# A change to a kernel

A Trainium2 kernel in Tile. Each change is traced through the code before it is run; then its result is given, and at the end why.

## The inputs

From the reference program:

~~~python
D_MODEL = 1024
BATCH = 1
SEQ = 512
DEPTH = 1
MEM_LEN = 256
CONV_W = D_MODEL
CONV_K = 3
SB_HEADS = 8
SB_HEAD_DIM = 128
SB_W = SB_HEADS * SB_HEAD_DIM
Q_BLOCK = 128
X_HEADS = 4
X_HEAD_DIM = D_MODEL // X_HEADS
D_FF = 2816
RMS_EPS = 1e-6
PROJ_SIZES = (CONV_W, CONV_W, CONV_W, SB_W, SB_W, SB_W, D_MODEL, D_MODEL)
kernel_name = 'hybrid_conv_stickbreak_macaron_layer'
_drawn_inputs = setup_inputs
def setup_inputs(seed: int = 0) -> dict:
    key = jax.random.key(seed)
    ks = jax.random.split(key, 21)
    f32 = jnp.float32
    def dense(k, shape):
        return jax.random.normal(k, shape, f32) * (shape[0] ** -0.5)
    def gain(k):
        return 1.0 + 0.01 * jax.random.normal(k, (D_MODEL,), f32)
    return {
        'x': jax.random.normal(ks[0], (BATCH, SEQ, D_MODEL), f32),
        'mem': jax.random.normal(ks[1], (BATCH, MEM_LEN, D_MODEL), f32),
        'g_ffn1': gain(ks[2]),
        'w_ffn1_gu': dense(ks[3], (D_MODEL, 2 * D_FF)),
        'w_ffn1_down': dense(ks[4], (D_FF, D_MODEL)),
        'g_mix': gain(ks[5]),
        'w_in': dense(ks[6], (D_MODEL, sum(PROJ_SIZES))),
        'b_gate': 0.01 * jax.random.normal(ks[7], (2 * D_MODEL,), f32),
        'conv_w': jax.random.normal(ks[8], (CONV_K, CONV_W), f32) * (CONV_K ** -0.5),
        'w_conv_out': dense(ks[9], (CONV_W, D_MODEL)),
        'w_attn_out': dense(ks[10], (SB_W, D_MODEL)),
        'w_o': dense(ks[11], (D_MODEL, D_MODEL)),
        'g_cross': gain(ks[12]),
        'g_mem': gain(ks[13]),
        'w_cq': dense(ks[14], (D_MODEL, D_MODEL)),
        'w_ckv': dense(ks[15], (D_MODEL, 2 * D_MODEL)),
        'w_co': dense(ks[16], (D_MODEL, D_MODEL)),
        'g_ffn2': gain(ks[17]),
        'w_ffn2_gu': dense(ks[18], (D_MODEL, 2 * D_FF)),
        'w_ffn2_down': dense(ks[19], (D_FF, D_MODEL)),
        'g_final': gain(ks[20]),
    }
def setup_inputs(seed=0):
    import zlib
    import numpy as np
    out = dict(_drawn_inputs(seed))
    spreads = {}
    factors = {'g_ffn1': 8.0,
     'g_mix': 6.147,
     'b_gate': 33.378,
     'g_cross': 64.0,
     'g_mem': 64.0,
     'g_ffn2': 64.0,
     'g_final': 34.837}
    for name, (base, spread) in spreads.items():
        noise = np.random.default_rng([zlib.crc32(name.encode()), seed]).standard_normal(out[name].shape)
        drawn = base * np.exp(spread * noise) if base else spread * noise
        out[name] = __import__('jax').numpy.asarray(drawn.astype(out[name].dtype))
    for name, factor in factors.items():
        out[name] = (out[name] * factor).astype(out[name].dtype)
    return out
~~~

## The kernel

This version passes the check below. Parts that the changes do not touch are left out, as marked.

~~~python
from contextlib import ExitStack, contextmanager
import concourse.bass as bass
import concourse.tile as tile
from concourse import mybir
from concourse._compat import with_exitstack
from concourse.masks import make_identity
F32 = mybir.dt.float32
F32R = mybir.dt.float32r
I32 = mybir.dt.int32
AF = mybir.ActivationFunctionType
ALU = mybir.AluOpType
AX = mybir.AxisListType
P = 128
S = 512
D = 1024
KC = D // P
M = 256
FF = 2816
FC = FF // P
HEADS = 8
XH = 4
EPS = 1e-6
G_FFN1, G_MIX, G_CROSS, G_MEM, G_FFN2 = (8 * i for i in range(5))
B_GC, B_GS = 40, 48
CW = 56
NCONST = 80
# ... lines 27 to 39 left out
WIDE = 1408
AHEAD = 2
UNITS_AHEAD, LOADS_AHEAD = 4, 5
@with_exitstack
def layer_kernel(ctx, tc, xt, xr, memt, consts, g_final, w_gu1, w_dn1, w_dt1, w_qk, w_v, w_cx, w_cb, w_gate,
                 w_mix, w_o, w_ck, w_cv, w_cq, w_co, w_gu2, w_dn2, w_dt2, out):
    nc = tc.nc
    cpool = ctx.enter_context(tc.tile_pool(name="cpool", bufs=1))
# ... lines 48 to 54 stand in the diff
            for name, n in bufs.items():
                pools[name] = s.enter_context(tc.tile_pool(name=nm(name), bufs=n, reuse_waits="tile"))
            yield
    names = {}
# ... lines 59 to 66 stand in the diff
        return psum.tile(list(shape), F32, tag="ps", name=nm("ps"))
    def zbank():
        return psum.tile([P, S], F32, tag="ps", name=nm("z"))
    cst = cpool.tile([P, NCONST], F32, name="cst")
    def col(base, i):
        return cst[:, base + i:base + i + 1]
    ident = cpool.tile([P, P], F32, name="ident")
    ones = cpool.tile([P, P], F32, name="ones")
    nc.gpsimd.memset(ones, 1.0)
# ... lines 76 to 78 left out
    for _ in range(8):
        nc.tensor.matmul(warm[:, :P], ones, ones, start=True, stop=True)
    make_identity(nc, ident)
    def mul(out_, a, b):
        nc.vector.tensor_tensor(out=out_, in0=a, in1=b, op=ALU.mult)
    def split_hi(hi, src, scale=None):
        if scale is None:
            nc.scalar.activation(hi, src, AF.Copy)
        else:
            nc.scalar.activation(hi, src, AF.Copy, scale=scale)
    def split_lo(lo, src, hi, scale=None):
        if scale is None:
            nc.vector.tensor_tensor(out=lo, in0=src, in1=hi.bitcast(F32), op=ALU.subtract)
# ... lines 92 to 100 stand in the diff
    def split_narrow(src, scale=None):
        t = act_tile(F32R)
        hi, lo = t[:, :M], t[:, M:]
        split_hi(hi, src, scale)
        split_lo(lo, src, hi, scale)
        return hi, lo
    def split_some(src, c):
        hi = act_tile(F32R)
        lo = act_tile(F32R)
# ... lines 110 to 112 left out
    def mm3(ps, wh, wl, xh, xl, first, last, **kw):
        nc.tensor.matmul(ps, wh, xh, start=first, stop=False, **kw)
        nc.tensor.matmul(ps, wh, xl, start=False, stop=False, **kw)
        nc.tensor.matmul(ps, wl, xh, start=False, stop=last, **kw)
    prog = []
    def step(fn, block=None, half=0, width=P):
        prog.append((fn, block, half, width))
    def run():
        order = [n for n, s in enumerate(prog) if s[1] is not None]
        blocks = []
        for n in order:
            if not any(b is prog[n][1] for b in blocks):
                blocks.append(prog[n][1])
# ... lines 126 to 146 stand in the diff
            while ready < min(want, len(order)):
                prepare(order[ready])
                ready += 1
            if block is None:
                fn()
            else:
                fn(*parts.pop(n))
                used += 1
        prog.clear()
    held = []
    def evacuate(fn):
        if held:
            held.append(fn)
        else:
            fn()
# ... lines 162 to 166 left out
        for fn in fns:
            fn()
    def tile_step(block, half, xs, evac, n=S, k0=0, ktot=KC, box=None):
        box = {} if box is None else box
        def fn(hi, lo):
            nk = hi.shape[1]
            if k0 == 0:
                box["ps"] = bank((P, n))
            ps = box["ps"]
            for k in range(nk):
                mm3(ps, hi[:, k, :], lo[:, k, :], *xs[k0 + k], k0 + k == 0, k0 + k == ktot - 1)
            if k0 + nk == ktot:
                evacuate(lambda: evac(ps))
        step(fn, block, half)
    def rows_steps(blocks, xs, ntok, evac):
        ps = {}
        for q in range(4):
            def fn(hi, lo, q=q):
                for t in range(ntok):
                    if q == 0:
                        ps[t] = bank()
                    c = slice(t * P, (t + 1) * P)
                    for k in range(2):
                        kk = 2 * q + k
                        xh, xl = xs[kk]
                        nc.tensor.matmul(ps[t], xh[:, c], hi[:, k, :], start=kk == 0, stop=False)
                        nc.tensor.matmul(ps[t], xh[:, c], lo[:, k, :], start=False, stop=False)
                        nc.tensor.matmul(ps[t], xl[:, c], hi[:, k, :], start=False, stop=kk == KC - 1)
                    if q == 3:
# ... lines 196 to 205 stand in the diff
            sq = self.square(h)
            if self.acc is None:
                self.acc = sq
            else:
                nc.vector.tensor_tensor(out=self.acc, in0=self.acc, in1=sq, op=ALU.add)
        def reduce(self, last=None):
            nt = self.n // P
            ps = zbank()
            parts = [self.acc] if last is None else [self.acc, last]
            for part in parts:
                for t in range(nt):
                    nc.tensor.matmul(ps[:, t:t + 1], part[:, t * P:(t + 1) * P], ones[:, 0:1],
                                     start=part is self.acc and t == 0, stop=part is parts[-1],
                                     skip_group_check=True)
            self.newton(ps[:, :nt])
        def newton(self, sums):
            nt = self.n // P
            v = spool.tile([P, nt], F32, tag="nv", name=nm("nv"))
            nc.vector.tensor_scalar(out=v, in0=sums, scalar1=1.0 / D, scalar2=EPS, op0=ALU.mult, op1=ALU.add)
            yi = spool.tile([P, nt], I32, tag="nyi", name=nm("nyi"))
            nc.vector.tensor_scalar(out=yi, in0=v.bitcast(I32), scalar1=1, scalar2=None,
                                    op0=ALU.logical_shift_right)
            y0 = spool.tile([P, nt], I32, tag="ny0", name=nm("ny0"))
            nc.vector.tensor_scalar(out=y0, in0=yi, scalar1=-1.0, scalar2=float(0x5F3759DF),
                                    op0=ALU.mult, op1=ALU.add)
            y = y0.bitcast(F32)
            for _ in range(3):
                a = spool.tile([P, nt], F32, tag="na", name=nm("na"))
                nc.vector.scalar_tensor_tensor(out=a, in0=y, scalar=-0.5, in1=y, op0=ALU.mult, op1=ALU.mult)
                b = spool.tile([P, nt], F32, tag="nb", name=nm("nb"))
                nc.vector.tensor_tensor(out=b, in0=a, in1=v, op=ALU.mult)
                y2 = spool.tile([P, nt], F32, tag="ny", name=nm("ny"), bufs=8)
                nc.vector.scalar_tensor_tensor(out=y2, in0=b, scalar=1.5, in1=y, op0=ALU.add, op1=ALU.mult)
                y = y2
            self.cols = y
        def diagonal(self):
            self.dg = act_tile(F32R), act_tile(F32R)
            for t in range(self.n // P):
                hi, lo = (d[:, t * P:(t + 1) * P] for d in self.dg)
# ... lines 245 to 261 left out
    class Unit:
        def __init__(self, fn, need=-1):
            self.fn, self.need, self.parts = fn, need, None
    class Plan:
        def __init__(self):
            self.steps, self.units, self.loads, self.loaded = [], [], [], 0
        def step(self, fn):
            self.steps.append((fn, None))
# ... lines 270 to 275 left out
        def start_loads(self, upto):
            while self.loaded < min(upto, len(self.loads)):
                self.loads[self.loaded]()
                self.loaded += 1
        def run(self):
            made = 0
            place = {id(u): n for n, u in enumerate(self.units)}
            for fn, last in self.steps:
                if last is not None:
                    while made < min(place[id(last)] + 1 + UNITS_AHEAD, len(self.units)):
                        x = self.units[made]
                        self.start_loads(x.need + 1 + LOADS_AHEAD)
                        x.parts = x.fn()
                        made += 1
# ... lines 290 to 302 stand in the diff
        EARLY = {1: ("x1", 1), 2: ("x2", None), 5: ("x1", "x3", "x1"), 3: ("x3", 1), 6: ("x1", "x1", "x2"),
                 7: ("x3", None), 4: ("x2", None)}
        LATE = {**EARLY, 2: ("x2", "x2", "x1"), 6: ("x1", None), 4: ("x1", None)}
        DMA_ONLY = {**EARLY, 5: ("x1", 2), 6: ("x1", 3), 4: ("x1", None)}
        def unit(self, i, u):
            tiles = [x for x in self.chain[i] if isinstance(x, str)]
            return self.plan.unit(lambda: self.make(i, u), max(self.at[x, u] for x in tiles))
# ... lines 310 to 317 stand in the diff
            if len(then) == 2:
                src, dst = (self.t[k, u] for k in then)
                nc.vector.tensor_tensor(out=dst, in0=dst, in1=src, op=ALU.add)
            elif then[0] is not None:
                nc.gpsimd.dma_start(out=x, in_=self.src[u][then[0]], accum_op=ALU.add)
            return [(hi[:, j:j + self.n], lo[:, j:j + self.n]) for j in range(0, m, self.n)]
    def mm_strassen(ps, sides, units, first, last, **kw):
        parts = [x for u in units for x in u.parts]
        for k, ((ah, al), (bh, bl)) in enumerate(zip(sides, parts)):
# ... lines 327 to 372 stand in the diff
            def evac(i, t, ps):
                t2 = t + 2
                plus, minus = ([c[:, x:x + 1] for x in range(4)] for c in (r.cols, negr))
                if i == 1:
                    copy(("g", t), ps, plus[t])
# ... lines 378 to 384 left out
                elif i == 6:
                    fused(a["u", t], ps, minus[t])
                    mul(a["g", t], a["g", t], a.pop(("u", t)))
                elif i == 7:
                    fused(a["u", t2], ps, minus[t2])
                elif i == 4:
                    copy(("g", t2), ps, plus[t2], AF.Silu)
# ... lines 392 to 398 stand in the diff
                    nc.tensor.transpose(out=ps[:, n * P:(n + 1) * P], in_=a["g", t][:, chunk * P:(chunk + 1) * P],
                                        identity=ident)
                nc.scalar.activation(e[:, 2 * c:2 * c + 2, :].rearrange("p k c -> p (k c)"), ps, AF.Copy)
            nc.vector.tensor_tensor(out=e[:, 4:7:2, :], in0=e[:, 1:4:2, :],
                                    in1=e[:, 0:1, :].to_broadcast([P, 2, 256]), op=ALU.subtract)
            nc.vector.tensor_tensor(out=e[:, 5, :], in0=e[:, 6, :], in1=e[:, 1, :], op=ALU.add)
            nc.vector.tensor_tensor(out=e[:, 7, :], in0=e[:, 5, :], in1=e[:, 2, :], op=ALU.subtract)
            nc.gpsimd.dma_start(out=spilled[:, :, place, :], in_=e[:, 1:, :])
        place, late, row = 0, None, 0
        for b, (_, n) in enumerate(BLOCKS):
# ... lines 409 to 415 stand in the diff
                    w.load(x, u)
# ... lines 417 to 424 stand in the diff
                if opens:
                    banks[name] = bank((P, n))
                ps = banks[name]
                sides = [tuple(x[:, k * 256 + t * P:k * 256 + (t + 1) * P] for x in parts[i]) for k in range(4)]
                mm_strassen(ps, sides, us, opens, True, skip_group_check=not opens)
                evac(i, t, ps)
            for p, i in enumerate(UP):
                if p in turns:
                    plan.step(turns[p])
                if b == 0:
                    plan.unit(lambda i=i: make_side(i), -1)
                us = [w.unit(i, u) for u in range(units)]
                for t in range(2):
                    plan.steps.append((lambda i=i, us=us, t=t, banks=banks, n=n, evac=evac:
                                       product(i, us, t, banks, n, evac), us[-1]))
            m = n // P // 2
            late = [lambda a=a, j=j, m=m, p=place + j: turn(a, j, m, p) for j in range(m)]
            place += m
        for job in late:
# ... lines 444 to 456 stand in the diff
                box["raw"] = side_tile(F32)[:, :m * 256]
                nc.sync.dma_start(out=box["raw"], in_=spilled[:, SIDE.index(i), a:a + m, :].rearrange("p n c -> p (n c)"))
            def make():
                sign = -1.0 if i == 6 else None
                hi, lo = (side_tile(F32R)[:, :m * 256] for _ in range(2))
                split_hi(hi, box["raw"], sign)
                split_lo(lo, box["raw"], hi, sign)
                return hi, lo
            return plan.unit(make, plan.load(load))
        def evac(i, t, ps):
# ... lines 467 to 474 stand in the diff
            if opens and a == 0:
                banks[name] = bank()
            ps = banks[name]
            sides = [tuple(x[:, k * 256 + t * P:k * 256 + (t + 1) * P] for x in sd.parts) for k in range(m)]
            mm_strassen(ps, sides, us, opens and a == 0, a + m == n, skip_group_check=not opens)
            if a + m == n:
                evac(i, t, ps)
        cuts = list(range(0, n, 4))
# ... lines 483 to 489 stand in the diff
            us = []
            for u in range(a // 2, (a + m + 1) // 2):
                for x, first in (("x1", 1), ("x3", 5), ("x2", 2)):
                    if i == first:
                        w.load(x, u)
# ... lines 495 to 548 stand in the diff
    negones = pools["c"].tile([P, P], F32R, name="negones")
    negtri = pools["c"].tile([P, P], F32R, name="negtri")
    nc.vector.tensor_scalar(out=ones_r, in0=ones, scalar1=1.0, scalar2=None, op0=ALU.mult)
    def late_constants():
# ... lines 553 to 565 left out
    def ev_q(hd, ps):
# ... lines 567 to 570 left out
    def ev_k(hd, ps):
# ... lines 572 to 574 left out
    qk_blocks = [w_qk[hd] for hd in range(HEADS)]
    def q_step(hd):
        tile_step(qk_blocks[hd], 0, xm, lambda ps: ev_q(hd, ps))
    def k_step(hd):
        tile_step(qk_blocks[hd], 1, xm, lambda ps: ev_k(hd, ps))
# ... lines 580 to 602 left out
        nc.scalar.activation(t, t, AF.Exp, scale=-1.0)
# ... lines 604 to 610 left out
        hi, lo = wide_tile(F32R), wide_tile(F32R)
# ... lines 612 to 623 left out
        t, sp, after = sps.pop(hd)
# ... lines 625 to 677 left out
    def ev_gate(m, j, ps, sig=True):
        t = act_tile()
        mul(t, ps, rm.row)
# ... lines 681 to 683 left out
    def sigmoid(m, j):
        nc.scalar.activation(gates[m, j], gates[m, j], AF.Sigmoid, bias=col((B_GC, B_GS)[j], m))
    gate_blocks = [w_gate[m] for m in range(KC)]
    def gate_step(m, j, sig=True):
# ... lines 688 to 695 stand in the diff
    values(0)
    cb_blocks = [w_cb[i] for i in range(KC // 2)]
    for hd in range(HEADS):
        late = hd < LATE
        step(lambda hd=hd: scores(hd))
        if hd < HEADS - 1:
            q_step(hd + 1)
            k_step(hd + 1)
# ... lines 704 to 707 left out
        tile_step(cx, 0, xm, ev_cc)
        step(lambda hd=hd: sticks(hd))
        tile_step(cx, 1, xm, lambda ps, hd=hd: ev_cx(hd, ps))
        tile_step(cb_blocks[hd // 2], hd % 2, xm, lambda ps, late=late: ev_cb(late, ps))
        step(lambda hd=hd, late=late: gather(hd, late))
        if hd == 3:
            values(1)
# ... lines 715 to 721 stand in the diff
        if m - 1 < LATE:
            step(lambda i=m - 1: split_late(i))
    mg = []
    def ev_conv_out(m, ps):
        mul(gates[m, 0], gates[m, 0], ps)
    def ev_attn_out(m, ps):
        g, f = gates.pop((m, 1)), gates.pop((m, 0))
        mul(g, g, ps)
        nc.vector.tensor_tensor(out=f, in0=f, in1=g, op=ALU.add)
        mg.append(split(f))
    for m in range(KC):
        block = w_mix[m]
        tile_step(block, 0, yc, lambda ps, m=m: ev_conv_out(m, ps))
        tile_step(block, 1, ys, lambda ps, m=m: ev_attn_out(m, ps))
# ... lines 736 to 753 stand in the diff
            tile_step(block, j, mg, lambda ps, m=2 * i + j: after_mixer(m, ps))
            if i == 0 and j == 0:
                step(load_mem)
            if i == 1 and j == 0:
                step(split_mem)
            if i == 3 and j == 0:
                step(rmem.reduce)
    step(hold)
# ... lines 762 to 772 left out
    for u in range(XH):
        block = w_ck[u]
# ... lines 775 to 787 left out
    def softmax(hd):
        for two in range(2):
# ... lines 790 to 807 left out
            for i in range(2):
                half = e[:, i * M:(i + 1) * M]
                nc.vector.tensor_scalar(out=half, in0=half, scalar1=rec[:, i:i + 1], scalar2=None, op0=ALU.mult)
                es[hd, 2 * two + i] = half
    def turn(hd):
        pt = [bank(), bank()]
        for t in range(4):
            for mc in range(2):
                nc.tensor.transpose(out=pt[mc][:, t * P:(t + 1) * P], in_=es[hd, t][:, mc * P:(mc + 1) * P],
                                    identity=ident)
# ... lines 818 to 838 left out
    step(lambda: mix(0))
    step(lambda: turn(1))
    step(lambda: softmax(2))
    cq_steps(3)
    step(lambda: mix(1))
    step(lambda: turn(2))
    step(lambda: softmax(3))
    cross_values(1)
# ... lines 847 to 853 stand in the diff
    for i in range(KC // 2):
        block = w_co[i]
# ... lines 856 to 904 stand in the diff
    return np.ascontiguousarray(
        w.reshape(k // P, P, n // 256, 2, P).transpose(2, 1, 3, 0, 4).reshape(n // 256, P, -1))
def _paired(a, b):
    import numpy as np
    k, n = a.shape
    both = np.stack([w.reshape(k // P, P, n // P, P).transpose(2, 1, 0, 3) for w in (a, b)], axis=2)
    return np.ascontiguousarray(both.reshape(n // P, P, -1))
# ... lines 912 to 914 left out
    for ks, (n, m) in ((k1, n1), (k1, n2), (k2, n2), (k2, n1)):
# ... lines 916 to 931 left out
def kernel(**inputs):
# ... lines 933 to 936 left out
    cb, cc, cx, q, k, v, gc, gs = (i["w_in"][:, D * n:D * (n + 1)] for n in range(8))
    def chan(a):
        return a.reshape(-1, P).T
    consts = np.concatenate(
        [chan(i[n]) for n in ("g_ffn1", "g_mix", "g_cross", "g_mem", "g_ffn2", "b_gate")]
        + [chan(i["conv_w"])], axis=1)
    dn1, dt1 = _down(i["w_ffn1_down"])
# ... lines 944 to 950 stand in the diff
        "w_gu1": _up(i["w_ffn1_gu"]),
        "w_dn1": dn1,
        "w_dt1": dt1,
        "w_qk": _paired(q, k),
# ... lines 955 to 970 left out
    for name, a in arrays.items():
        a = np.ascontiguousarray(a)
        feed[f"in_{name}"] = a
        args.append(nc.dram_tensor(f"in_{name}", a.shape, mybir.dt.from_np(a.dtype), kind="ExternalInput").ap())
    args.append(nc.dram_tensor("out_t", (S // P, P, D), F32, kind="ExternalOutput").ap())
# ... lines 976 to 979 left out
~~~

## The check

Each version is built for the chip and then run in the instruction-level simulator with its race detector on. The run must end, and the outputs must be finite and agree with the reference within bounds. A version can fail by a data race, a semaphore race, a deadlock, NaN or inf, wrong values, a read of memory that it has not written, or a refusal by the build. The simulator fills memory that was never written with NaN and refuses most reads of bytes that still belong to an earlier tile. Tile gives a tile its slot at its first write; tiles of one tag take their slots in the order in which the code first writes them, while other ready work may be reordered; a deadlock over slots is found when the kernel is built.

## Change 1, to the kernel above

~~~diff
--- before.py
+++ after.py
@@ -48,7 +48,13 @@
     spool = ctx.enter_context(tc.tile_pool(name="spool", bufs=4))
     psum = ctx.enter_context(tc.tile_pool(name="psum", bufs=8, space=bass.MemoryType.PSUM))
     dram = ctx.enter_context(tc.tile_pool(name="dram", bufs=1, space=bass.MemoryType.DRAM))
+    kept = ctx.enter_context(tc.tile_pool(name="kept", bufs=1))
+    KEPT = dict(x1=((P, 1024), 4), whi=((P, 1024), 3), wlo=((P, 1024), 3), E=((P, 4, S), 2), A=((P, S), 8),
+                first=((P, 1024), 2))
     pools = {}
+    def kept_tile(tag, dt=F32):
+        shape, n = KEPT[tag]
+        return kept.tile(list(shape), dt, tag=tag, name=nm(tag), bufs=n)
     @contextmanager
     def phase(**bufs):
         with ExitStack() as s:
@@ -59,8 +65,14 @@
     def nm(base):
         names[base] = names.get(base, 0) + 1
         return f"{base}{names[base]}"
-    def act_tile(dt=F32, shape=(P, S)):
-        return pools["a"].tile(list(shape), dt, tag="A", name=nm("a"))
+    def act_tile(dt=F32):
+        return pools["a"].tile([P, S], dt, tag="a", name=nm("a"))
+    def front():
+        out = [(kept_tile("A", F32R), kept_tile("A", F32R)) for _ in range(4)]
+        for _ in range(2):
+            t = kept_tile("E", F32R)
+            out += [(t[:, 0, :], t[:, 1, :]), (t[:, 2, :], t[:, 3, :])]
+        return out
     def wide_tile(dt=F32):
         return pools["a"].tile([P, WIDE], dt, tag="Z", name=nm("w"), bufs=3)
     def bank(shape=(P, S)):
@@ -92,9 +104,8 @@
         else:
             nc.vector.scalar_tensor_tensor(out=lo, in0=src, scalar=scale, in1=hi.bitcast(F32),
                                            op0=ALU.mult, op1=ALU.subtract)
-    def split(src, scale=None):
-        hi = act_tile(F32R)
-        lo = act_tile(F32R)
+    def split(src, scale=None, room=None):
+        hi, lo = room or (act_tile(F32R), act_tile(F32R))
         split_hi(hi, src, scale)
         split_lo(lo, src, hi, scale)
         return hi, lo
@@ -126,21 +137,21 @@
         raws, parts = [], {}
         def load():
             block = blocks[len(raws)]
-            raw = pools["w"].tile([P, 2048], F32, tag="raw", name=nm("raw"), bufs=2)
-            nc.sync.dma_start(out=raw[:, :block.shape[-1]], in_=block)
-            raws.append(raw)
+            raws.append([])
+            for half in range(2):
+                raw = kept_tile("x1")
+                nc.sync.dma_start(out=raw, in_=block[:, half * 1024:(half + 1) * 1024])
+                raws[-1].append(raw)
         def prepare(n):
             _, block, half, width = prog[n]
             at = next(i for i, b in enumerate(blocks) if b is block)
             while len(raws) < min(at + 2, len(blocks)):
                 load()
-            m = block.shape[-1] // 2
-            hi = pools["w"].tile([P, 1024], F32R, tag="whi", name=nm("whi"))
-            lo = pools["w"].tile([P, 1024], F32R, tag="wlo", name=nm("wlo"))
-            src = raws[at][:, half * m:(half + 1) * m]
-            split_hi(hi[:, :m], src)
-            split_lo(lo[:, :m], src, hi[:, :m])
-            parts[n] = tuple(t[:, :m].rearrange("p (k c) -> p k c", c=width) for t in (hi, lo))
+            hi, lo = kept_tile("whi", F32R), kept_tile("wlo", F32R)
+            src = raws[at][half]
+            split_hi(hi, src)
+            split_lo(lo, src, hi)
+            parts[n] = tuple(t.rearrange("p (k c) -> p k c", c=width) for t in (hi, lo))
         ready = used = 0
         for n, (fn, block, _, _) in enumerate(prog):
             want = 0 if n == 0 else used + 1 if block is None else used + 1 + AHEAD
@@ -196,10 +207,10 @@
                         evacuate(lambda t=t: evac(t, ps[t]))
             step(fn, blocks[q // 2], q % 2, 512)
     class Norm:
-        def __init__(self, n=S):
-            self.n, self.acc = n, None
+        def __init__(self, n=S, room=act_tile):
+            self.n, self.acc, self.room = n, None, room
         def square(self, h):
-            sq = act_tile()[:, :self.n]
+            sq = self.room()[:, :self.n]
             nc.scalar.activation(sq, h, AF.Square)
             return sq
         def add(self, h):
@@ -290,13 +301,12 @@
                 fn()
     class Weights:
         STARTS = {"x1": 0, "x2": 3, "x3": 2}
-        def __init__(self, plan, tiles, n, chain):
-            self.plan, self.src, self.n, self.t, self.at, self.chain = plan, tiles, n, {}, {}, chain
+        def __init__(self, plan, tiles, n, chain, tags):
+            self.plan, self.src, self.n, self.t, self.at, self.chain, self.tags = plan, tiles, n, {}, {}, chain, tags
             self.size = [q[0].shape[-1] for q in tiles]
         def load(self, x, u):
             def fn():
-                tag = x if u < 4 or x == "x2" else x + "b"
-                t = pools["w"].tile([P, 1024], F32, tag=tag, name=nm(x), bufs=xbufs[tag])[:, :self.size[u]]
+                t = weight_tile(self.tags[x] + ("b" if u >= 4 and x != "x2" else ""))[:, :self.size[u]]
                 nc.sync.dma_start(out=t, in_=self.src[u][self.STARTS[x]])
                 self.t[x, u] = t
             self.at[x, u] = self.plan.load(fn)
@@ -310,8 +320,8 @@
         def make(self, i, u):
             x, *then = self.chain[i]
             x = self.t[x, u]
-            hi, lo = (pools["w"].tile([P, 1024], F32R, tag=tag, name=nm(tag), bufs=xbufs["w"])
-                      for tag in ("whi", "wlo"))
+            parity["n"] += 1
+            hi, lo = (weight_tile(tag + ("" if parity["n"] % 5 < 3 else "b"), F32R) for tag in ("whi", "wlo"))
             m = self.size[u]
             split_hi(hi[:, :m], x)
             split_lo(lo[:, :m], x, hi[:, :m])
@@ -327,46 +337,61 @@
             nc.tensor.matmul(ps, ah, bh, start=first and k == 0, stop=False, **kw)
             nc.tensor.matmul(ps, ah, bl, start=False, stop=False, **kw)
             nc.tensor.matmul(ps, al, bh, start=False, stop=last and k == len(parts) - 1, **kw)
-    xbufs = dict(x1=4, x1b=2, x2=3, x3=4, x3b=2, w=5)
-    def up(g, r, w_gu, begin, norm):
+    xbufs = dict(x1b=2, x2=3, x3=4, x3b=2, whib=2, wlob=2)
+    parity = {"n": 0}
+    def weight_tile(tag, dt=F32):
+        if tag in KEPT:
+            return kept_tile(tag, dt)
+        return pools["w"].tile([P, 1024], dt, tag=tag, name=nm(tag), bufs=xbufs[tag])
+    def side_tile(dt=F32R):
+        return pools["s"].tile([P, 1024], dt, tag="side", name=nm("s"))
+    def up(g, r, w_gu, begin, source, norm):
         plan, parts = Plan(), {}
         spilled = dram.tile([P, 7, len(PAIRS), 256], F32, name=nm("spilled"))
         negr = spool.tile([P, 4], F32, tag="negr", name=nm("negr"))
         def half(t):
             return t.rearrange("p (k c) -> p k c", c=256)
         box = {}
-        def prepare():
-            x = [pools["e"].tile([P, 4, S], F32, tag="E", name=nm("x")) for _ in range(2)]
+        def operands():
+            x = box["x"] = [kept_tile("E") for _ in range(2)]
             box["a11"], box["a21"], box["a12"], box["a22"] = (x[k][:, :, s:s + 256] for k in range(2) for s in (0, 256))
-            for k in range(KC):
-                nc.scalar.activation(x[k // 4][:, k % 4, :], h[k], AF.Copy, scale=col(g, k))
-                if k == 3:
-                    make_side(1)
+            return x
+        def scale(ks):
+            for k in ks:
+                x = box["x"][k // 4][:, k % 4, :]
+                nc.scalar.activation(x, source[k] if source else x, AF.Copy, scale=col(g, k))
         def make_side(i):
-            if i in parts:
+            a11, a21, a12, a22 = (box[k] for k in ("a11", "a21", "a12", "a22"))
+            hi, lo = (kept_tile("first", F32R), kept_tile("first", F32R)) if i == 1 else (side_tile(), side_tile())
+            parts[i] = hi, lo
+            if i in (1, 2):
+                for k in range(4):
+                    x = source[4 * (i - 1) + k][:, :256] if source else box["x"][i - 1][:, k, :256]
+                    c, gain = slice(k * 256, (k + 1) * 256), col(g, 4 * (i - 1) + k)
+                    split_hi(hi[:, c], x, gain)
+                    split_lo(lo[:, c], x, hi[:, c], gain)
+                if i == 2:
+                    scale(range(KC))
                 return
-            a11, a21, a12, a22 = (box[k] for k in ("a11", "a21", "a12", "a22"))
             def sum_(out, a, b, op):
                 nc.gpsimd.tensor_tensor(out=out, in0=a, in1=b, op=op)
             if i == 5:
-                box["v"] = half(pools["w"].tile([P, 1024], F32, tag="wlo", name=nm("v"), bufs=xbufs["w"]))
+                box["v"] = half(weight_tile("wlob"))
                 sum_(box["v"], a22, a21, ALU.subtract)
                 sum_(a21, a11, a21, ALU.subtract)
                 sum_(a11, box["v"], a11, ALU.add)
                 sum_(a12, a11, a12, ALU.subtract)
-            src = {1: a11, 2: a12, 5: box.get("v"), 3: a12, 6: a11, 7: a21, 4: a22}[i]
+            src = {5: box.get("v"), 3: a12, 6: a11, 7: a21, 4: a22}[i]
             sign = -1.0 if i == 6 else None
-            hi, lo = (pools["s"].tile([P, 1024], F32R, tag="side", name=nm("s")) for _ in range(2))
             split_hi(half(hi), src, sign)
             split_lo(half(lo), src, half(hi), sign)
-            parts[i] = hi, lo
-            if i == 2:
+            if i == 5:
                 norm()
                 nc.vector.tensor_scalar(out=negr, in0=r.cols, scalar1=-1.0, scalar2=None, op0=ALU.mult)
         def evac_of(n):
             a = {}
             def copy(key, ps, scale, func=AF.Copy):
-                a[key] = act_tile()[:, :n]
+                a[key] = kept_tile("A")[:, :n]
                 nc.scalar.activation(a[key], ps, func, scale=scale)
             def fused(out, ps, scale):
                 nc.vector.scalar_tensor_tensor(out=out, in0=ps, scalar=scale, in1=out, op0=ALU.mult, op1=ALU.add)
@@ -392,7 +417,7 @@
                     mul(a["g", t2], a["g", t2], a.pop(("u", t2)))
             return a, evac
         def turn(a, j, m, place):
-            e = pools["e"].tile([P, 8, 256], F32, tag="E", name=nm("e"))
+            e = kept_tile("E").rearrange("p k (a c) -> p (k a) c", c=256)
             for c, (chunk, order) in enumerate(((j, (2, 3, 0, 1)), (j + m, (0, 1, 2, 3)))):
                 ps = bank()
                 for n, t in enumerate(order):
@@ -409,7 +434,8 @@
             per = 1024 // n
             units = 4 // per
             w = Weights(plan, [[w_gu[row + q * units + u] for q in range(4)] for u in range(units)], n,
-                        Weights.EARLY if b else Weights.DMA_ONLY)
+                        Weights.EARLY if b else Weights.DMA_ONLY,
+                        dict(x1="x2" if b == 1 else "x1", x2="x2" if b > 1 else "x1", x3="x3"))
             row += 4 * units
             for x in w.STARTS:
                 for u in range(units):
@@ -417,8 +443,7 @@
             a, evac = evac_of(n)
             turns = dict(zip((1, 2), late)) if late is not None else {}
             if b == 0:
-                plan.step(begin(plan))
-                plan.step(prepare)
+                plan.step(lambda: begin(plan, operands()))
             banks = {}
             def product(i, us, t, banks, n, evac):
                 opens, name = i in OPENS, (BANK[i], t)
@@ -444,13 +469,11 @@
             plan.step(job)
         plan.run()
         return spilled
-    def down(spilled, ht, w_dn, w_dt, before, done):
+    def down(spilled, res, w_dn, w_dt, before, done, between={}):
         plan, n = Plan(), len(PAIRS)
         tiles = [[w_dn[q * (n // 2) + u] for q in range(4)] for u in range(n // 2)] + [[w_dt[q] for q in range(4)]]
-        w = Weights(plan, tiles, 512, Weights.LATE)
+        w = Weights(plan, tiles, 512, Weights.LATE, dict(x1="x3", x2="x2", x3="x1"))
         banks = {}
-        def side_tile(dt):
-            return pools["s"].tile([P, 1024], dt, tag="side", name=nm("s"))
         def side(i, a, m):
             box = {}
             def load():
@@ -467,8 +490,9 @@
             t2 = t + 2
             tok, half, f = {1: (t, 0, 0.5), 2: (t, 0, 0.5), 5: (t2, 1, -0.5), 3: (t, 1, -0.5), 6: (t, 1, -0.5),
                             7: (t2, 1, -0.5), 4: (t2, 0, 0.5)}[i]
-            o = ht[:, tok, half * 512:(half + 1) * 512]
-            nc.vector.scalar_tensor_tensor(out=o, in0=ps, scalar=f, in1=o, op0=ALU.mult, op1=ALU.add)
+            o = res(tok, half)
+            nc.vector.scalar_tensor_tensor(out=o, in0=ps.rearrange("p (m c) -> p m c", c=P), scalar=f, in1=o,
+                                           op0=ALU.mult, op1=ALU.add)
             done(i, t)
         def product(i, sd, us, a, m, t):
             opens, name = i in OPENS, (BANK[i], t)
@@ -483,7 +507,7 @@
         order = [(i, a) for i in DOWN[:2] for a in cuts[:-1]] + [(i, cuts[-1]) for i in DOWN[:2]]
         order += [(i, a) for i in DOWN[2:] for a in cuts]
         for place, (i, a) in enumerate(order):
-            if place == 2:
+            if place == 0:
                 plan.step(before)
             m = min(a + 4, n) - a
             sd = side(i, a, m)
@@ -495,54 +519,79 @@
                 us.append(w.unit(i, u))
             for t in range(2):
                 plan.steps.append((lambda i=i, sd=sd, us=us, a=a, m=m, t=t: product(i, sd, us, a, m, t), us[-1]))
+            if (i, a) in between:
+                plan.step(between[i, a])
         plan.run()
-    h_all = cpool.tile([P, KC, S], F32, name="h")
-    h = [h_all[:, k, :] for k in range(KC)]
-    r1 = Norm()
-    xm, rm = [], Norm()
-    def load_x(plan):
-        def chunks(a, b):
-            nc.sync.dma_start(out=h_all[:, a:b, :], in_=xt[a:b].rearrange("k p s -> p k s"))
-        def fn():
-            chunks(0, 2)
-            nc.sync.dma_start(out=cst, in_=consts)
-            chunks(2, 4)
-            plan.start_loads(2)
-            chunks(4, 6)
-            chunks(6, 8)
-        return fn
+    h_all = cpool.tile([P, KC, S // P, P], F32, name="h")
+    h = [h_all[:, k].rearrange("p t c -> p (t c)") for k in range(KC)]
+    def residual(tok, half):
+        return h_all[:, 4 * half:4 * half + 4, tok, :]
+    r1, rm = Norm(), Norm()
+    xm, room = [None] * KC, []
+    def load_x(plan, x):
+        order = []
+        def start(fn):
+            if order:
+                with tc.issue_after(order[-1].ins):
+                    order.append(fn())
+            else:
+                order.append(fn())
+        def quarter(k, s_):
+            start(lambda: nc.sync.dma_start(out=x[k][:, :, s_:s_ + 256],
+                                            in_=xt[4 * k:4 * k + 4, :, s_:s_ + 256].rearrange("k p s -> p k s")))
+        nc.gpsimd.dma_start(out=cst, in_=consts)
+        quarter(0, 0)
+        plan.start_loads(2)
+        quarter(1, 0)
+        plan.start_loads(4)
+        quarter(0, 256)
+        quarter(1, 256)
+        plan.start_loads(6)
+        nc.sync.dma_start(out=h_all, in_=xr)
+    def squares_of(tok, half, sums):
+        sq = side_tile(F32)[:, :S]
+        nc.scalar.activation(sq.rearrange("p (k c) -> p k c", c=P), residual(tok, half), AF.Square,
+                             accum_out=sums[:, 4 * half + tok:4 * half + tok + 1])
+    def add_halves(sums, n=4):
+        both = spool.tile([P, n], F32, tag="both", name=nm("both"))
+        nc.vector.tensor_tensor(out=both, in0=sums[:, :n], in1=sums[:, 4:4 + n], op=ALU.add)
+        return both
     def norm1():
-        ps = zbank()
-        for k in range(KC):
-            sq = act_tile()
-            nc.scalar.activation(sq, h[k], AF.Square)
-            for t in range(4):
-                nc.tensor.matmul(ps[:, t:t + 1], sq[:, t * P:(t + 1) * P], ones[:, 0:1], start=k == 0 and t == 0,
-                                 stop=k == KC - 1, skip_group_check=True)
-        r1.newton(ps[:, :4])
-    with phase(s=14, w=1):
-        with phase(e=2, a=8):
-            spilled = up(G_FFN1, r1, w_gu1, load_x, norm1)
-        with phase(h=1, a=2):
-            ht = pools["h"].tile([P, S // P, D], F32, name="ht1")
-            nc.gpsimd.dma_start(out=ht, in_=xr.rearrange("t p d -> p t d"))
-            sums = spool.tile([P, 4], F32, name="sums1", bufs=1)
-            def squares(i, t):
-                tok = {2: t, 4: t + 2}.get(i)
-                if tok is not None:
-                    sq = pools["a"].tile([P, D], F32, tag="sq", name=nm("sq"))
-                    nc.scalar.activation(sq, ht[:, tok, :], AF.Square, accum_out=sums[:, tok:tok + 1])
-            down(spilled, ht, w_dn1, w_dt1, lambda: None, squares)
-            rm.newton(sums)
-            for m in range(KC):
-                ps = bank()
-                for t in range(4):
-                    nc.tensor.transpose(out=ps[:, t * P:(t + 1) * P], in_=ht[:, t, m * P:(m + 1) * P], identity=ident)
-                nc.scalar.activation(h[m], ps, AF.Copy)
-    mixer_pools = phase(w=3, a=61, c=1)
+        sums = spool.tile([P, 8], F32, tag="sums1", name="sums0", bufs=2)
+        for tok in range(4):
+            for half in range(2):
+                squares_of(tok, half, sums)
+        r1.newton(add_halves(sums))
+    turned = {}
+    def turn_tokens(ms, ts):
+        for m in ms:
+            if m not in turned:
+                turned[m] = bank()
+        for t in ts:
+            for m in ms:
+                nc.tensor.transpose(out=turned[m][:, t * P:(t + 1) * P], in_=h_all[:, m, t, :], identity=ident)
+    def split_turned(ms):
+        for m in ms:
+            ps = turned.pop(m)
+            xm[m] = split(ps, col(G_MIX, m), room[(m + 4) % KC])
+            nc.scalar.activation(h[m], ps, AF.Copy)
+    with phase(s=12, w=1):
+        spilled = up(G_FFN1, r1, w_gu1, load_x, None, norm1)
+        sums = spool.tile([P, 8], F32, tag="sums1", name="sums1", bufs=2)
+        def squares(i, t):
+            part = {2: (t, 0), 3: (t, 1), 7: (t + 2, 1), 4: (t + 2, 0)}.get(i)
+            if part is not None:
+                squares_of(*part, sums)
+        def upper():
+            room.extend(front())
+            for m in range(4, KC):
+                turn_tokens([m], range(4))
+                split_turned([m])
+        down(spilled, residual, w_dn1, w_dt1, lambda: None, squares,
+             {(2, 8): upper, (4, 4): lambda: turn_tokens(range(4), (0, 1))})
+        rm.newton(add_halves(sums))
+    mixer_pools = phase(a=43, c=1)
     mixer_pools.__enter__()
-    for m in range(KC):
-        xm.append(split(h[m], col(G_MIX, m)))
     fence = pools["c"].tile([P, S], F32, name="fence")
     ceil = pools["c"].tile([P, S], F32, name="ceil")
     ones_r = pools["c"].tile([P, P], F32R, name="ones_r")
@@ -688,8 +737,24 @@
         tile_step(gate_blocks[m], j, xm, lambda ps: ev_gate(m, j, ps, sig))
     LATE = 5
     step(hold)
-    q_step(0)
-    k_step(0)
+    first = {}
+    def first_part(j, ks, hi=None, lo=None):
+        if hi is not None:
+            first[j] = bank(), hi, lo
+        ps, hi, lo = first[j]
+        for k in ks:
+            mm3(ps, hi[:, k, :], lo[:, k, :], *xm[k], k == 4, k == 3)
+        if ks[0] == 0:
+            evacuate(lambda: (ev_q, ev_k)[j](0, ps))
+    step(lambda: turn_tokens(range(4), (2,)))
+    step(lambda hi, lo: first_part(0, range(4, KC), hi, lo), qk_blocks[0], 0)
+    def lower():
+        turn_tokens(range(4), (3,))
+        split_turned(range(4))
+    step(lower)
+    step(lambda hi, lo: first_part(1, range(4, KC), hi, lo), qk_blocks[0], 1)
+    step(lambda: first_part(0, range(4)))
+    step(lambda: first_part(1, range(4)))
     step(rm.spread_and_release)
     step(late_constants)
     step(lambda: mul(row2, rm.row, rm.row))
@@ -715,7 +780,8 @@
     step(lambda: (sigmoid(0, 0), sigmoid(0, 1)))
     def split_late(i):
         for lst in (ys, yc):
-            lst[i] = split(lst[i])
+            t = kept_tile("first", F32R) if i == 0 else None
+            lst[i] = split(lst[i], room=None if t is None else (t[:, :S], t[:, S:]))
     for m in range(1, KC):
         gate_step(m, 0)
         gate_step(m, 1)
@@ -736,18 +802,23 @@
     xc, rc = [], Norm()
     def after_mixer(m, ps):
         nc.vector.tensor_tensor(out=h[m], in0=ps, in1=h[m], op=ALU.add)
-        xc.append(split(h[m], col(G_CROSS, m)))
+        if not xc:
+            room[:] = front()
+        xc.append(split(h[m], col(G_CROSS, m), room[m]))
         rc.add(h[m])
     mx, rmem = [], Norm(M)
     def load_mem():
-        t = pools["w"].tile([P, KC, M], F32, tag="raw", name=nm("raw"), bufs=2)
-        nc.sync.dma_start(out=t, in_=memt.rearrange("p (k c) -> p k c", c=M))
-        mx.append(t)
+        for half in range(2):
+            t = kept_tile("x1").rearrange("p (k c) -> p k c", c=M)
+            nc.sync.dma_start(out=t, in_=memt[:, half * 1024:(half + 1) * 1024].rearrange("p (k c) -> p k c", c=M))
+            mx.append(t)
     def split_mem():
-        t = mx.pop()
+        raw = list(mx)
+        mx.clear()
         for k in range(KC):
-            mx.append(split_narrow(t[:, k, :], col(G_MEM, k)))
-            rmem.add(t[:, k, :])
+            t = raw[k // 4][:, k % 4, :]
+            mx.append(split_narrow(t, col(G_MEM, k)))
+            rmem.add(t)
     for i in range(KC // 2):
         block = w_o[i]
         for j in range(2):
@@ -847,7 +918,7 @@
     step(lambda: turn(3))
     step(lambda: mix(2))
     step(lambda: mix(3))
-    rf = Norm()
+    rf = Norm(room=lambda: kept_tile("A"))
     def after_cross(m, ps):
         nc.vector.tensor_tensor(out=h[m], in0=ps, in1=h[m], op=ALU.add)
         rf.add(h[m])
@@ -856,49 +927,41 @@
         for j in range(2):
             tile_step(block, j, os_, lambda ps, m=2 * i + j: after_cross(m, ps))
     run()
-    rf.reduce()
     mixer_pools.__exit__(None, None, None)
-    with phase(s=14, w=1):
-        with phase(e=2, a=8):
-            spilled = up(G_FFN2, rf, w_gu2, lambda plan: lambda: None, lambda: None)
-        with phase(h=1, a=2):
-            ht = pools["h"].tile([P, S // P, D], F32, name="ht2")
-            gain = pools["h"].tile([P, D], F32, name="gain")
-            nc.sync.dma_start(out=gain, in_=g_final.partition_broadcast(P))
-            sums2 = spool.tile([P, 8], F32, name="sums2", bufs=1)
-            def turn_back():
+    with phase(s=12, w=1):
+        spilled = up(G_FFN2, rf, w_gu2, lambda plan, x: None, h, rf.reduce)
+        gain = kept_tile("E").rearrange("p k c -> p (k c)")[:, :D]
+        nc.sync.dma_start(out=gain, in_=g_final.partition_broadcast(P))
+        sums2 = spool.tile([P, 8], F32, name="sums2", bufs=1)
+        def turn_back():
+            for m in range(KC):
+                ps = bank()
                 for t in range(4):
-                    for half in range(2):
-                        ps = bank()
-                        for m in range(4):
-                            nc.tensor.transpose(out=ps[:, m * P:(m + 1) * P],
-                                                in_=h[4 * half + m][:, t * P:(t + 1) * P], identity=ident)
-                        nc.scalar.activation(ht[:, t, half * 512:(half + 1) * 512], ps, AF.Copy)
-            def squares2(i, t):
-                tok, half = {2: (t, 0), 3: (t, 1), 7: (t + 2, 1), 4: (t + 2, 0)}.get(i, (None, None))
-                if tok is None:
-                    return
-                sq = pools["a"].tile([P, 512], F32, tag="sq", name=nm("sq"))
-                nc.scalar.activation(sq, ht[:, tok, half * 512:(half + 1) * 512], AF.Square,
-                                     accum_out=sums2[:, 4 * half + tok:4 * half + tok + 1])
-                if i in (2, 4):
-                    finish(tok)
-            def finish(tok):
-                ro = Norm(P)
-                both = spool.tile([P, 1], F32, tag="both", name=nm("both"))
-                nc.vector.tensor_tensor(out=both, in0=sums2[:, tok:tok + 1], in1=sums2[:, 4 + tok:5 + tok], op=ALU.add)
-                ro.newton(both)
-                for half in (1, 0):
-                    c = slice(half * 512, (half + 1) * 512)
-                    o = ht[:, tok, c]
-                    if half:
-                        mul(o, o, gain[:, c])
-                        nc.scalar.activation(o, o, AF.Copy, scale=ro.cols)
-                    else:
-                        nc.vector.scalar_tensor_tensor(out=o, in0=o, scalar=ro.cols, in1=gain[:, c], op0=ALU.mult,
-                                                       op1=ALU.mult)
-                    nc.sync.dma_start(out=out[tok][:, c], in_=o)
-            down(spilled, ht, w_dn2, w_dt2, turn_back, squares2)
+                    nc.tensor.transpose(out=ps[:, t * P:(t + 1) * P], in_=h[m][:, t * P:(t + 1) * P],
+                                        identity=ident)
+                nc.scalar.activation(h[m], ps, AF.Copy)
+        def squares2(i, t):
+            part = {2: (t, 0), 3: (t, 1), 7: (t + 2, 1), 4: (t + 2, 0)}.get(i)
+            if part is not None:
+                squares_of(*part, sums2)
+            if i in (2, 4):
+                finish(part[0])
+        def finish(tok):
+            ro = Norm(P)
+            both = spool.tile([P, 1], F32, tag="both", name=nm("both"))
+            nc.vector.tensor_tensor(out=both, in0=sums2[:, tok:tok + 1], in1=sums2[:, 4 + tok:5 + tok], op=ALU.add)
+            ro.newton(both)
+            for half in (1, 0):
+                c = slice(half * 512, (half + 1) * 512)
+                o, gh = residual(tok, half), gain[:, c].rearrange("p (k c) -> p k c", c=P)
+                if half:
+                    mul(o, o, gh)
+                    nc.scalar.activation(o, o, AF.Copy, scale=ro.cols)
+                else:
+                    nc.vector.scalar_tensor_tensor(out=o, in0=o, scalar=ro.cols, in1=gh, op0=ALU.mult,
+                                                   op1=ALU.mult)
+                nc.sync.dma_start(out=out[tok][:, c].rearrange("p (k c) -> p k c", c=P), in_=o)
+        down(spilled, residual, w_dn2, w_dt2, turn_back, squares2)
 def _tiles(w):
     import numpy as np
     k, n = w.shape
@@ -944,7 +1007,7 @@
     dn2, dt2 = _down(i["w_ffn2_down"])
     arrays = {
         "xt": i["x"][0].T.reshape(KC, P, S),
-        "xr": i["x"][0].reshape(S // P, P, D),
+        "xr": i["x"][0].reshape(S // P, P, KC, P).transpose(1, 2, 0, 3),
         "memt": i["mem"][0].T.reshape(KC, P, M).transpose(1, 0, 2).reshape(P, KC * M),
         "consts": consts,
         "g_final": i["g_final"].reshape(1, D),
~~~

### Trace

1. The diff in order.
 - New pool `kept`: `x1` 4, `whi` 3, `wlo` 3, `E` 2, `A` 8, `first` 2. `act_tile` moves to tag `a`; `front()` takes 8 `A` and 2 `E` tiles.
 - `split` and `Norm` gain `room`.
 - Mixer weights load as two `x1` halves instead of one `raw`.
 - `Weights` gets a tag map; `whi`/`whib` alternate by `parity`.
 - `up` splits sides 1 and 2 straight from the source, and `norm()` moves from side 2 to side 5. Side tiles fall from 14 to 12.
 - `down` writes through `residual` into `h_all`, with `between` steps.
 - `h_all` becomes `[P, KC, 4, P]`, and `xr` is re-laid to match.
 - Transposes into the mixer are split over `upper`, (4,4), one step and `lower`; the first q/k products run as halves.
 - `split_late`, `load_mem`, `rf` and the final phase follow these tags.

2. Space, FFN phase. `kept` is 16+12+12+16+16+8 = 80 KiB. `s` is 12×4 = 48, and `w` is (2+3+4+2+2+2)×4 = 60. The sum is 188 KiB. Before: 56 for `s`, 25×4 = 100 for `w`, 16 for `e`, 16 for `a`, also 188. `spool` gains only one extra `sums1` slot. This phase does not grow in a way that matters.

3. Space, mixer. Old: 61×2048 + 16384 + 24576 = 165888 bytes. New: 81920 + 43×2048 = 169984 bytes, 4096 more. Wide tiles add 16896, printed `c` tiles 5632, and `h`, `cst`, `ident`, `ones` 17728. The printed total is 210240 bytes, against 192512+17728 = 210240 in the FFN phase. The two peaks are equal, about 2.7 KiB below 208 KiB, before `spool`. Hidden `c` tiles, if any, cannot be counted; the printed part fits.

4. Is `r.cols` set before evac(1) reads it, now that `norm()` sits in side 5? With two weight units, the units are side1, w, w, side2, w, w, side5. The first product's last unit is index 2, so the loop makes min(2+1+4) = 7 units, indices 0 to 6, which includes side5. With one unit per product side5 is index 4, and six are made. `norm()` precedes the first product either way.

5. `v` takes a `wlob` slot. In FFN1 parities 1,2 use `wlo` and 3,4 use `wlob`, so with two units both `wlob` slots hold product 2's weights when `v` is first written. Does `v` wait on something that waits on `v`? Its slot comes free after product 2's matmuls. Those need side2 and w2, whose splits are emitted before `v`. evac(1) does wait on `v` through side5 and `norm1`. Separate adds of products 1 and 2 (`1: (t, 0, 0.5), 2: (t, 0, 0.5)`) point to separate banks for 1 and 2, though `BANK` is not printed. Product 2 then needs no evacuation, so this is a stall rather than a cycle.

6. `side` slots in `up`. Sides 2 and 5 hold 4; the eight `squares_of` scratches make 12 at most; then sides 3,6,7,4 need 8 beside the 4. That is exactly 12, side 1 being in `first`.

7. `side` slots in `down`, where all raws and scratch share 12. Units per place: side, w, w. At a step the current side and the next hold 4. For the one after, `start_loads(need+1+5)` allows its raw and five more, 6 in a stretch with no weight loads. Its hi and lo make 12. After its raw is split 11 remain, and the `squares_of` scratch is the twelfth. Earlier pairs are released by matmuls already emitted. The count fits with nothing spare.

8. Weight tags. Block 0: x1 and x2 share `x1`, 2+2 of 4. Block 1 puts x1 in `x2` (2 of 3) and x2 in `x1`, into block 0's x2 slots. Block 2 reverses; its second x2 load waits for block 1's x1. In `down` six units use `x3`+`x3b` and `x1`+`x1b`, 4+2 each; x2 has three rotating slots.

9. Data before read. FFN1 side 1 reads `x[0][:, k, :256]` and side 2 `x[1]`, both loaded by `quarter`; `scale` overwrites only after those reads. Side 5 needs a21 and a22, filled by the 256 quarters. FFN2 writes all of `x` from `h` in `scale`. `xr` transposes to (P, KC, 4, P), equal to `h_all`. `turn_back` puts channel tile m, token tile t at `h_all[:, m, t]`, which is what `residual` reads.

10. `upper` at (2,8) transposes channels 512 to 1023 and overwrites them in `h`. Are they final? They are written by 5, 3, 6, 7. `DOWN` is not printed; `LATE` lets 2 add x2 into x1 for 4, which puts 2 before 4 and after the other x1 users, while `squares` closes half 1 at 3 and 7. Tokens 0 and 1 of half 0 close at 2, before (4,4); tokens 2 and 3 are turned in the mixer after 4. Their squares are emitted before the overwrite.

11. PSUM. Four `turned` banks persist from (4,4), with two for product 4, then one for `first_part`, until `lower` frees them. Six of eight is comfortable. `split_lo` reads one PSUM operand, which VectorE permits; the Trainium skill's PSUM page limits it to one.

12. q/k halves: the group starts at k == 4 and stops at k == 3, issued 4..7 then 0..3. The q weights stay live over `lower`, so the fourth `whi` waits on `first_part(0, range(4))`. That needs only `lower`'s splits, emitted before the fourth prepare. No cycle.

13. `a` slots: 16 `xm` tiles leave for `front`, and `split_late(0)` puts two pairs into `first`, four tiles. 61−16 = 45 less 4 is 41, under 43 at the gate peak. `xc` returns to `front` after `xm` is dead, and `rf` uses `A` after `xc`. The cross-attention peak lies partly in omitted lines; it loses at most two slots against the old pool.

14. `load_mem` takes two `x1` halves where it took one of two `raw` tiles: the same share in the same order. Blocks are now assumed 2048 wide; the printed packers `_paired` and the 256-wide tiles give 8×2×128 = 2048.

15. No fault is established. The riskiest new access is the 12-slot `side` rotation in `down`, with `v` in `wlob` next. The first is closed by `LOADS_AHEAD` 5 and `UNITS_AHEAD` 4 reaching exactly 12; the second by product 2's operands being emitted before `v`. The forecast is a pass, with a slot deadlock as the likeliest alternative.

Verdict before the run: it passes the check (chance of passing: 73 in 100).

### Result

The version passed the check.

## Why change 1 passed

A near version deadlocked:

~~~text
DeadlockException: Deadlock detected!
Tile a172_5809 (needed by I-5811, InstActivation from kernel.py::98) is waiting for a slot of tag 'a' of pool 'a1' (bufs=43); all of that tag's slots are held by a112_4898, a113_4899, a114_4915, a115_4916, a129_5162, a130_5163, a131_5179, a132_5180, a138_5259, a139_5290, a142_5414, a143_5415, a144_5431, a145_5432, a146_5470, a147_5502, a148_5505, a149_5506, a150_5509, a151_5510, a152_5546, a153_5578, a154_5581, a155_5582, a156_5585, a157_5586, a158_5622, a159_5654, a160_5657, a161_5658, a162_5661, a163_5662, a164_5698, a165_5730, a166_5733, a167_5734, a168_5737, a169_5738, a170_5774, a171_5806 [cut]
[cut]
~~~

From that version to this one (the hunks that bear on the fault; 5 others are left out):

~~~diff
--- before.py
+++ after.py
@@ -777,5 +781,6 @@
     def split_late(i):
         for lst in (ys, yc):
-            lst[i] = split(lst[i])
+            t = kept_tile("first", F32R) if i == 0 else None
+            lst[i] = split(lst[i], room=None if t is None else (t[:, :S], t[:, S:]))
     for m in range(1, KC):
         gate_step(m, 0)
~~~

The tightest place was tag `a`, 43 slots, while gates are still being made and `split_late` runs.

In the near version, tile `a172` waits there, likely for the hi tile of `split_late(4)`. The 40 holders printed before the cut match:
- three heads split in `gather` and `ev_cb`: 12 tiles;
- four `split_late` quads, such as a148 to a151: 16;
- six gate pairs: 12.

The three cut names likely include the raw `ys[4]` and `yc[4]`. Those raws are freed only by the two splits of `split_late(4)`, whose first tile is the one that waits. Split tiles and gates are freed by the `w_mix` products, which need every `ys` and `yc` split. That closes the cycle.

The differing line is `t = kept_tile("first", F32R) if i == 0 else None`. It puts quad 0 in the two `first` slots, idle after side 1 of the first `up`, and returns four `a` slots. The near state drops to 39 held. The first split reaches 41; releasing its raw and making the second gives 42.

The deciding rule, from the message and the code: a new tile waits while all its tag's slots are held by tiles whose release depends on it. The near version was never a program, so no chip ran it.

The trace in hindsight. Step 13 decided it: it names the `first` line that the near version lacks. Its count is false: "41, under 43 at the gate peak" subtracts pool sizes. Counting tiles, 12 for three heads, 16 for four quads and 16 gates make 44, or 45 if the third cut tile is still held, if nothing is released before the last gate. The pass is then likely explained by the first mixer products running ahead (m = 0, and m = 1 if a second slot is needed), since the add of `g` into `f` frees `g` without a new `a` tile; not shown by a run. Step 15 ranked `side` and `wlob` as riskiest; the near run failed on `a`. The pass settles the slot doubts of steps 5 to 8. Steps 5, 10 and 13 rested partly on left-out lines (`BANK`, `DOWN`, cross-attention).

To carry over. When a change shrinks a shared tag's slots, count the tiles live at its tightest write, including those whose release needs the tile being made, rather than subtracting from the old pool size.
